# A change to a kernel

A Trainium2 kernel in raw Bass. Each change is traced through the code before it is run; then its result is given, and at the end why.

## The inputs

From the reference program:

~~~python
D_MODEL = 1024
BATCH = 1
SEQ = 1024
DEPTH = 1
MEM_LEN = 256
EPS = 1e-6
NEG = -1e30
MAX_POS_OFFSET = 4096
MLA_HEADS = 4
MLA_NOPE = 64
MLA_ROPE = 32
MLA_V = 64
MLA_Q_RANK = 192
MLA_KV_RANK = 128
MLA_OUT = MLA_HEADS * MLA_V
ROPE_THETA = 10000.0
LRU_WIDTH = 512
LRU_BLOCKS = 8
LRU_BLOCK = LRU_WIDTH // LRU_BLOCKS
CONV_W = 4
LRU_C = 8.0
DIFF_HEADS = 4
DIFF_DK = 32
DIFF_DV = 2 * DIFF_DK
DIFF_QK = DIFF_HEADS * 2 * DIFF_DK
DIFF_OUT = DIFF_HEADS * DIFF_DV
MIX_WIDTH = MLA_OUT + LRU_WIDTH + DIFF_OUT
IN_SPLITS = (
    MLA_Q_RANK,
    MLA_Q_RANK + MLA_KV_RANK,
    MLA_Q_RANK + MLA_KV_RANK + MLA_ROPE,
    MLA_Q_RANK + MLA_KV_RANK + MLA_ROPE + LRU_WIDTH,
    MLA_Q_RANK + MLA_KV_RANK + MLA_ROPE + 2 * LRU_WIDTH,
    MLA_Q_RANK + MLA_KV_RANK + MLA_ROPE + 2 * LRU_WIDTH + DIFF_QK,
    MLA_Q_RANK + MLA_KV_RANK + MLA_ROPE + 2 * LRU_WIDTH + 2 * DIFF_QK,
)
N_BUCKETS = 32
MAX_DIST = 128
CROSS_HEADS = 4
CROSS_DH = D_MODEL // CROSS_HEADS
~~~

The reference program's inputs, by name, type and shape:

~~~text
x: float32 [1, 1024, 1024]
mem: float32 [1, 256, 1024]
positions: int32 [1, 1024]
rel_bias: float32 [32, 4]
norm_mix: float32 [1, 1024]
w_in: float32 [1, 1024, 2144]
mla_q_norm: float32 [1, 192]
mla_w_uq: float32 [1, 192, 384]
mla_kv_norm: float32 [1, 128]
mla_w_ukv: float32 [1, 128, 512]
lru_conv_w: float32 [1, 4, 512]
lru_conv_b: float32 [1, 512]
lru_w_a: float32 [1, 8, 64, 64]
lru_b_a: float32 [1, 8, 64]
lru_w_x: float32 [1, 8, 64, 64]
lru_b_x: float32 [1, 8, 64]
lru_lambda: float32 [1, 512]
diff_lambda: float32 [1, 4, 32]
diff_norm: float32 [1, 64]
out_norm_mla: float32 [1, 256]
out_norm_lru: float32 [1, 512]
w_out: float32 [1, 1024, 1024]
norm_cross: float32 [1, 1024]
norm_mem: float32 [1, 1024]
w_cq: float32 [1, 1024, 1024]
w_ckv: float32 [1, 1024, 2048]
w_co: float32 [1, 1024, 1024]
norm_ffn: float32 [1, 1024]
peer_w_q: float32 [1, 1024, 1024]
peer_keys: float32 [1, 2, 128, 64]
peer_u: float32 [1, 16384, 1024]
peer_v: float32 [1, 16384, 1024]
norm_final: float32 [1024]
~~~

## The kernel

This version passes the check below. Parts that the changes do not touch are left out, as marked.

~~~python
import math
from contextlib import ExitStack
import concourse.bass as bass
import numpy as np
from concourse import mybir
F32 = mybir.dt.float32
I32 = mybir.dt.int32
U32 = mybir.dt.uint32
ALU = mybir.AluOpType
ACT = mybir.ActivationFunctionType
AX_X = mybir.AxisListType.X
P = 128
D = 1024
KT = D // P
SEQ = 1024
NB = SEQ // P
MEM = 256
# ... lines 18 to 20 left out
MLA_H, NOPE, ROPE, MLA_V = 4, 64, 32, 64
Q_RANK, KV_RANK = 192, 128
MLA_SCALE = 1.0 / math.sqrt(NOPE + ROPE)
ROPE_THETA = 10000.0
LRU_W, LRU_G, CONV_W = 512, 64, 4
LT = LRU_W // P
# ... lines 27 to 30 left out
CROSS_SCALE = 1.0 / math.sqrt(D // CROSS_H)
BUCKETS, MAX_DIST = 32, 128
HEADS, NKEYS, TOPK = 8, 128, 16
# ... lines 34 to 41 stand in the diff
MEM_SLICES = 4 * KT
BLOCK_SLICES = 2 * (IN_TILES + 4 * KT)
IN_SLICES = 2 * IN_TILES
CURVE = 2 * SEQ
PITCH = CURVE + P
_COLS = [("mix", KT), ("cross", KT), ("mem", KT), ("ffn", KT), ("qn", 2), ("kvn", 1), ("yn", KT), ("conv_w", CONV_W * LT),
         ("conv_b", LT), ("gate_b", 2 * LT), ("lam", LT), ("freq", 1), ("sign", 1)]
COL, N_COLS = {}, 0
# ... lines 50 to 222 left out
GATE_LAG = 1
DIAG_LAG = STEP + 2
SUM_LAG = STEP + 5
# ... lines 226 to 231 left out
NEAR = 4
# ... lines 233 to 236 left out
def program(nc, x, wstream, columns, w_uq, w_ukv, w_gates, keys_t, ffn_gain, final_gain, mem, positions, pos_cols,
            rel_bias, diff_lambda, peer_u, peer_v, out):
    with ExitStack() as ctx:
        def sb(name, shape, dt=F32):
            return ctx.enter_context(nc.sbuf_tensor(name, shape, dt))
        def pb(name, cols):
            return ctx.enter_context(nc.psum_tensor(name, [P, cols], F32))
        def sem(name):
            return ctx.enter_context(nc.semaphore(name))
        rows = sb("rows", [P, U_RING + V_RING, D])
        u_rows, v_rows = rows[:, 0:U_RING, :], rows[:, U_RING:U_RING + V_RING, :]
        w_ring = sb("w_ring", [P, W_RING, 2 * HALF])
        ident = sb("ident", [P, P])
        ones = sb("ones", [P, P])
# ... lines 251 to 263 stand in the diff
        x_next = sb("x_next", [P, D])
        x_cur = sb("x_cur", [P, D])
        xs = sb("xs", [P, D])
        hT = sb("hT", [P, KT, P])
        e0 = sb("e0", [P, D])
        e1 = sb("e1", [P, D])
        pT = sb("pT", [P, KT, P])
        bias_t = sb("bias_t", [P, 2, SEQ])
        x_in = bias_t[:, 1, :]
        feat_a = sb("feat_a", [P, KT * P])
        feat_b = sb("feat_b", [P, KT * P])
        conv_in = sb("conv_in", [P, LT, P + CONV_W - 1])
        h_last = sb("h_last", [P, LT])
        small = sb("small", [P, 128])
        gates_c = sb("gates_c", [P, 2 * LT])
        lru_c = sb("lru_c", [P, 2 * LT])
# ... lines 280 to 289 left out
        acts = sb("acts", [P, EXPERTS])
        coef = acts
        diag = sb("diag", [P, 4, P])
# ... lines 293 to 302 stand in the diff
        lru_x = e0[:, 0:512].rearrange("p (a t) -> p a t", a=LT)
        lru_a = e0[:, 512:1024].rearrange("p (a t) -> p a t", a=LT)
        lru_t = e1[:, 0:512].rearrange("p (a t) -> p a t", a=LT)
        lru_i = e1[:, 512:1024].rearrange("p (a t) -> p a t", a=LT)
        table = dots[:, 0:BUCKETS * DIFF_H]
        steps_t = acts[:, 0:(BUCKETS - 1) * DIFF_H]
        top_v = feat_b[:, 0:256].rearrange("p (a k) -> p a k", k=TOPK)
        top_i = feat_b[:, 256:512].bitcast(U32).rearrange("p (a k) -> p a k", k=TOPK)
        top_f = feat_b[:, 512:768].rearrange("p (a k) -> p a k", k=TOPK)
        best_v = feat_b[:, 768:896].rearrange("p (a k) -> p a k", k=TOPK)
        best_i = feat_b[:, 896:1024].bitcast(U32).rearrange("p (a k) -> p a k", k=TOPK)
        pick = pT[:, 0:4, :]
        pick_i = pT[:, 4:6, :].bitcast(U32)
        ids_next, g_next = pT[:, 6, :].bitcast(U32), pT[:, 7, :]
        mem_t = rows[:, 14:16, :].rearrange("p a (k m) -> p (a k) m", m=MEM)
        near = SEQ - P
# ... lines 319 to 328 left out
        ps_p = [pb("ps_p0", 512), pb("ps_p1", 512)]
        ps_s = pb("ps_s", D)
# ... lines 331 to 336 left out
        packed = nc.dram_tensor("packed", (BLOCK_SLICES // 2, P, 2 * HALF), F32, kind="Internal").ap()
        rope_d = nc.dram_tensor("rope_rows", (2, ROPE, SEQ), F32, kind="Internal").ap()
        cols_in, rows_in, pos_in, mem_in = sem("cols_in"), sem("rows_in"), sem("pos_in"), sem("mem_in")
        consts_in, g_handed = sem("consts_in"), sem("g_handed")
# ... lines 341 to 348 left out
        cleared = sem("cleared")
# ... lines 350 to 353 left out
        x_landed, rope_landed = sem("x_landed"), sem("rope_landed")
        bias_landed, bias_used = [sem("bias_landed0"), sem("bias_landed1")], sem("bias_used")
        handed = sem("handed")
# ... lines 357 to 364 stand in the diff
        s_ps, s_max, s_exp, w_done = sem("s_ps"), sem("s_max"), sem("s_exp"), sem("w_done")
        p_turned, pT_made, pv_ps = sem("p_turned"), sem("pT_made"), sem("pv_ps")
        y_made, y_turned, yT_made = sem("y_made"), sem("y_turned"), sem("yT_made")
        out_added = sem("out_added")
# ... lines 369 to 373 left out
        x_copied, gain_landed = sem("x_copied"), sem("gain_landed")
        ffn_spread, gain_spread = sem("ffn_spread"), sem("gain_spread")
        x_handed, ids_handed, v_ids_handed = sem("x_handed"), sem("ids_handed"), sem("v_ids_handed")
        u_landed = [sem(f"u_landed{i}") for i in range(U_RING)]
        v_landed = [sem(f"v_landed{i}") for i in range(V_RING)]
# ... lines 379 to 399 left out
        def bc(ap, shape):
            return ap.broadcast_to(shape)
# ... lines 402 to 456 left out
        def key_tiles(b):
            return 2 if isinstance(b, int) and b == 0 else wide[0]
# ... lines 459 to 467 left out
        def _(sp):
# ... lines 469 to 483 left out
            sp.dma_start(table[:, :], rel_bias.partition_broadcast(P)).then_inc(rows_in, 16)
            sp.dma_start(g_cur[:, 0:4 * DK], diff_lambda.partition_broadcast(P)).then_inc(rows_in, 16)
# ... lines 486 to 489 left out
            sp.dma_start(rows[:, 11, :].bitcast(I32), positions.partition_broadcast(P)).then_inc(pos_in, 16)
            sp.dma_start(pos_i[:, :], pos_cols).then_inc(pos_in, 16)
# ... lines 492 to 501 stand in the diff
                for c in range(2):
                    sp.wait_ge(pre["rope_done"], c + 1)
                    for a in range(4):
                        sp.dma_start(rope_d[c, :, a * 256:(a + 1) * 256], (cosines, sines)[c][a * ROPE:(a + 1) * ROPE, :])\
# ... lines 506 to 512 left out
            def store_rows():
# ... lines 514 to 516 left out
                with sp.If_eq(jumps, 0):
                    for reg, value in ((row_at, 0), (col_at, SEQ), (row_step, 0), (col_step, P)):
                        sp.reg_mov(reg, value)
                with sp.Else():
                    for reg, value in ((row_at, P), (col_at, 0), (row_step, P), (col_step, 0)):
                        sp.reg_mov(reg, value)
                    with sp.Fori(0, NB) as b:
                        for h in range(DIFF_H + 1):
                            sp.wait_ge(ones_made, 1)
                            sp.wait_ge(pre["band"], b * (DIFF_H + 1) + (h + 1))
                            sp.dma_start(bias_rows[h, bass.ds(b * P + P, P), 0:SEQ], rows[:, h, :]).then_inc(pre["stored"], 16)
# ... lines 528 to 533 left out
            def load_bias(b, h):
                turn = (h + 1) % (DIFF_H + 1)
                at, left = sp.snap(row_at, min_val=0, max_val=SEQ), sp.snap(col_at, min_val=0, max_val=SEQ)
# ... lines 537 to 547 left out
            def load_x(b):
                sp.wait_ge(ones_made, 1)
                ge(sp, bias_used, b * (DIFF_H + 1) - 1)
                sp.dma_start(x_in[:, :], x[bass.ds(b * P, P), :]).then_inc(x_landed, 16)
            def load_rope(b):
# ... lines 553 to 555 left out
                sp.dma_start(rope_t[NOPE:NOPE + ROPE, :, :],
                             rope_d[:, :, bass.ds(b * P, P)].rearrange("c r t -> r c t")).then_inc(rope_landed, 16)
# ... lines 558 to 618 left out
        def _(pool):
            pool.memset(ident[:, :], 0.0).then_inc(pool_step, 1)
# ... lines 621 to 623 left out
            pool.affine_select(out=ident[:, :], in_=ident[:, :], compare_op=ALU.not_equal, fill=1.0, base=0,
                               pattern=[[-1, P]], channel_multiplier=1).then_inc(consts_made, 1)
            pool.iota(counted.bitcast(I32), [[1, BUCKETS // 2 + 1]], base=0, channel_multiplier=0).then_inc(consts_made, 1)
            for k, start in enumerate(bucket_starts() + [3.0e38]):
                if k >= BUCKETS // 2:
                    pool.memset(limits[:, k + 1:k + 2], start).then_inc(pre["limits"], 1)
# ... lines 630 to 636 stand in the diff
                pool.memset(curve[h][:, SEQ:CURVE], NEG).then_inc(pre["blank"], 1)
            waited = dict.fromkeys((u_used, ids_handed, v_ids_handed), 0)
            def wait_next(semaphore):
                waited[semaphore] += 1
                pool.wait_ge(semaphore, waited[semaphore])
            def gather_u(b, j):
                wait_next(u_used)
                slot = row_slot(b, j, U_RING)
                pool.indirect_dma_start(u_rows[:, slot, :], None, peer_u,
                                        bass.IndirectOffsetOnAxis(ap=ids_u[:, j:j + 1], axis=0)).then_inc(u_landed[slot], 16)
            def gather_v(b, j):
                slot = row_slot(b, j, V_RING)
                before = b * EXPERTS + j - V_RING
# ... lines 650 to 656 left out
                pool.indirect_dma_start(v_rows[:, slot, :], None, peer_v,
                                        bass.IndirectOffsetOnAxis(ap=ids[:, j:j + 1], axis=0)).then_inc(v_landed[slot], 16)
# ... lines 659 to 672 left out
            def bias_of(add, wait, dist, mask, dst, heads):
# ... lines 674 to 688 left out
            with pool.Else():
# ... lines 690 to 705 left out
                pool.iota(ahead.bitcast(I32), [[1, SEQ]], base=0, channel_multiplier=-1).then_inc(ahead_made, 1)
# ... lines 707 to 737 left out
        def _(pe):
# ... lines 739 to 757 left out
            def mem_piece(i):
                if i == 0:
                    pe.wait_ge(pre["memT"], 2 * MT)
                if i < 2 * KT:
# ... lines 762 to 765 left out
                    at = (f // 2) % 2 * HALF + (f % 2) * MEM
                    for k in range(4):
                        kt = 4 * half + k
                        ins = pe.matmul(ps_sum[:, at:at + MEM], w[:, k, :], mem_t[:, kt, :], start=(kt == 0), stop=(kt == KT - 1))
                else:
                    n, kt = divmod(i - 2 * KT, KT)
# ... lines 772 to 793 left out
            def col_tile(b, i, dst, lhs=hT, second=None):
                for half in range(2):
# ... lines 796 to 798 left out
                    for k in range(4):
                        kt = 4 * half + k
                        ins = pe.matmul(dst, w[:, k, :], lhs[:, kt, :], start=(kt == 0), stop=(kt == KT - 1))
                    ins.then_inc(w_used, 1)
            def project(b, g, first, n):
                for i in range(n):
# ... lines 805 to 809 left out
                    dst = ps_p[g % 2][:, i * P:(i + 1) * P]
                    if g < 4:
                        col_tile(b, first + i, dst)
                    else:
                        for half in range(2):
                            w = block_slice(b, 2 * (first + i) + half).rearrange("p (k c) -> p k c", k=4)
                            for k in range(4):
                                kt = 4 * half + k
# ... lines 818 to 830 stand in the diff
                pe.wait_ge(gain_landed, 16)
                pe.wait_ge(kv_out, 2 * b + 2)
                pe.wait_ge(lat_n, b + 1)
                spread(gain_line, gain_spread)
# ... lines 835 to 843 left out
            def latents(b):
                pe.wait_ge(lat_sq, b + 1)
                ge(pe, handed, b)
                sq = pT
                pe.matmul(ps_lat[:, 0:P], ones[:, :], sq[:, 0, :], start=True, stop=False)
                pe.matmul(ps_lat[:, 0:P], ones[0:64, :], sq[0:64, 1, :], start=False, stop=True)
                pe.matmul(ps_lat[:, P:2 * P], ones[:, :], sq[:, 2, :], start=True, stop=True).then_inc(lat_sum, 1)
            def mla_up(b):
                pe.wait_ge(lat_n, b + 1)
                pe.wait_ge(proj_out[3], b + 1)
                for h in range(MLA_H):
                    dst = ps_p[1][:, h * P:(h + 1) * P]
                    pe.matmul(dst, wuq[:, 0, h * P:(h + 1) * P], latent_n[:, 0, :], start=True, stop=False)
# ... lines 857 to 864 stand in the diff
            def gates(b):
                pace.part(0.1)
                pe.wait_ge(conv_done, b + 1)
                pe.wait_ge(kv_out, 2 * b + 2)
# ... lines 869 to 875 stand in the diff
                pe.wait_ge(lru_sq, b + 1)
                for i in range(LT):
                    ins = pe.matmul(ps_p[0][:, 0:P], ones[:, :], lru_t[:, i, :], start=(i == 0), stop=(i == LT - 1))
                ins.then_inc(lru_sum, 1)
            def turn_p(b, m, src):
                for g, (t0, t1, bank) in enumerate(turn_groups(b)):
                    if g and key_tiles(b) > 4:
                        pe.wait_ge(pT_made, 16 * b + (2 * m + 1))
                    for t in range(t0, t1):
                        ins = pe.transpose(bank[:, (t - t0) * P:(t - t0 + 1) * P], src[:, t * P:(t + 1) * P], ident[:, :])
                    ins.then_inc(p_turned, 1)
            def key_spans(b):
                n = key_tiles(b) * P
                return [(c, min(c + 512, n)) for c in range(0, n, 512)]
            def scores(b, n):
# ... lines 891 to 897 stand in the diff
                        ins = pe.matmul(ps_s[:, c0:c1], q_diff[r:r + DK, half // 4, :], k_diff[r:r + DK, half // 4, c0:c1],
                                        start=True, stop=True)
                ins.then_inc(s_ps, 1)
            def values(b, m, bank, v, h):
                pe.wait_ge(pT_made, 16 * b + (2 * m + 2))
                for t in range(key_tiles(b)):
                    ins = pe.matmul(bank[:, h * DV:(h + 1) * DV], pT[:, t, :], v[:, t, h * DV:(h + 1) * DV],
                                    start=(t == 0), stop=(t == key_tiles(b) - 1))
                ins.then_inc(pv_ps, 1)
            def mla(b, h):
# ... lines 908 to 913 stand in the diff
                    scores(b, 0)
                scores(b, h + 1)
# ... lines 916 to 921 left out
                values(b, h, mla_o, v_mla, h)
            def diff(b, h):
# ... lines 924 to 929 left out
                turn_p(b, MLA_H + h, e0)
                pace.part(0.85)
                values(b, MLA_H + h, diff_o, v_diff, h)
# ... lines 933 to 940 left out
            def row_product(b, first, lhs, norm, made, count):
                for n in range(2):
                    for kt in range(KT):
# ... lines 944 to 950 left out
                        pe.matmul(ps_s[:, n * 512:(n + 1) * 512], lhs[:, kt, :], w, start=(kt == 0), stop=(kt == KT - 1)).then_inc(w_used, 1)
# ... lines 952 to 972 left out
            def cross_mix(b):
                pace.part(0.3)
                pe.wait_ge(c_norm, b + 1)
                for g in range(2):
                    for k in range(4):
                        ins = pe.transpose(ps_p[g][:, k * P:(k + 1) * P], e0[:, (4 * g + k) * P:(4 * g + k + 1) * P], ident[:, :])
# ... lines 979 to 981 left out
                for f in range(KT):
                    for m in range(MT):
                        ins = pe.matmul(ps_p[f // 4][:, (f % 4) * P:(f % 4 + 1) * P], mem_v[:, m, f * P:(f + 1) * P],
                                        pT[:, 2 * (f // 2) + m, :], start=(m == 0), stop=(m == MT - 1))
# ... lines 986 to 989 left out
            def peer_scores(b):
                pe.wait_ge(q_out, 4 * b + 4)
                for g in range(2):
                    pe.wait_ge(out_added, 4 * b + 4)
# ... lines 994 to 1001 stand in the diff
                "join": join, "mix_out": mix_out, "norm_cross": lambda b: norm(b, 1),
                "cross_q": lambda b: queries(b, 0, 25), "cross_scores": cross_scores, "cross_mix": cross_mix,
# ... lines 1004 to 1013 left out
            def add_row(bp, p):
                bp, j = row_of(bp, p, SUM_LAG)
                if j is not None and not on_vector(j):
                    n = sum_index(j)
                    pe.wait_ge(diag_made, bp * SUM_ROWS + n + 1)
                    slot = row_slot(bp, j, V_RING)
                    pe.wait_ge(v_landed[slot], row_landings(bp, j, V_RING))
                    if j == 0:
                        ge(pe, fin_sum, bp)
                    for c in range(2):
                        ins = pe.matmul(ps_sum[:, c * 512:(c + 1) * 512], diag[:, n % 4, :], v_rows[:, slot, c * 512:(c + 1) * 512],
                                        start=(n == 0), stop=(n == SUM_ROWS - 1), skip_group_check=True)
# ... lines 1026 to 1030 left out
                project(0, 0, 0, 3)
                curves()
            def second_project():
# ... lines 1034 to 1043 stand in the diff
                              "mla_up": lambda b: first_up(), "mla_0": lambda b: first_mla()}, 0)
            for pace.body, (first, last, wide[0]) in enumerate(LOOPS):
                if first == 2:
# ... lines 1047 to 1053 left out
            spread(gain_line, gain_spread)
# ... lines 1055 to 1057 left out
        def _(act):
            def copy(dst, src, scale=1.0):
                return act.activation(dst, src, ACT.Copy, scale=scale)
# ... lines 1061 to 1073 left out
            def out_curves():
                act.wait_ge(pre["curve_ps"], 1)
                for h in range(DIFF_H):
                    copy(curve[h][:, 0:near], bc(h_cur[:, h * P:h * P + 1], [P, near]))
                    copy(curve[h][:, near:SEQ], h_cur[:, h * P:(h + 1) * P]).then_inc(pre["curve"], 1)
            def early_exps():
                act.wait_ge(pre["abs"], 1)
                act.activation(small[:, 12:12 + LT], small[:, 8:8 + LT], ACT.Exp, scale=-1.0).then_inc(pre["exp"], 1)
                act.wait_ge(pre["lamsum"], 1)
                act.activation(lam_t[:, 2:4], lam_t[:, 0:2], ACT.Exp).then_inc(pre["lamexp"], 1)
            def spread_angles():
                act.wait_ge(cols_in, 16)
                at, own = slice(COL["freq"], COL["freq"] + 2), slice(NOPE, NOPE + ROPE)
                for a in (0, 1, 3):
                    copy(cols[a * ROPE:(a + 1) * ROPE, at], cols[own, at]).then_inc(pre["spread"], 1)
# ... lines 1089 to 1097 left out
            def opening(p):
                for i in pieces(p - 1):
# ... lines 1100 to 1105 left out
                    elif i in (3 * KT, 4 * KT):
                        n = i // KT - 3
                        act.wait_ge(w_used, IN_SLICES + 2 * KT + KT * (n + 1))
                        for t in range(MT):
                            copy(mem_v[:, t, n * 512:(n + 1) * 512], ps_sum[:, t * 512:(t + 1) * 512]).then_inc(pre["v_out"], 1)
            def project_0(b):
                pace.part(1)
                act.wait_ge(w_used, products(b, 6))
                copy(latent.rearrange("p a t -> p (a t)"), ps_p[0][:, 0:3 * P])
                copy(k_swap[NOPE:NOPE + ROPE, :], ps_p[0][96:128, P:2 * P]).then_inc(proj_out[0], 1)
            def project_1(b):
                pace.part(1)
                act.wait_ge(w_used, products(b, 14))
                copy(q_diff.rearrange("p a t -> p (a t)"), ps_p[1][:, 0:2 * P], DIFF_SCALE)
                copy(k_diff[:, :, bass.ds(b * P, P)], ps_p[1][:, 2 * P:4 * P].rearrange("p (a t) -> p a t", a=2)).then_inc(proj_out[1], 1)
            def project_2(b):
                pace.part(1)
                act.wait_ge(w_used, products(b, 22))
                copy(conv_in[:, :, CONV_W - 1:], ps_p[0][:, :].rearrange("p (a t) -> p a t", a=LT)).then_inc(proj_out[2], 1)
            def project_3(b):
# ... lines 1126 to 1128 left out
                act.activation(gelu_g.rearrange("p a t -> p (a t)"), ps_p[1][:, :], ACT.Gelu).then_inc(proj_out[3], 1)
            def project_4(b):
                pace.part(1)
                act.wait_ge(w_used, products(b, 34))
                copy(v_diff[:, bass.ds(b, 1), :].rearrange("p a c -> p (a c)"), ps_p[0][:, 0:2 * P]).then_inc(proj_out[4], 1)
# ... lines 1134 to 1147 stand in the diff
                        ins = act.activation(dst[:, i, :], ps_p[a][:, i * P:(i + 1) * P], ACT.Tanh,
                                             bias=gates_c[:, a * LT + i:a * LT + i + 1], scale=0.5)
                    ins.then_inc(gate_out, 1)
                act.wait_ge(gate_out, 2 * b + 2)
                for i in range(LT):
                    act.activation(lru_a[:, i, :], lru_t[:, i, :], ACT.Exp, bias=lru_c[:, i:i + 1], scale=lru_c[:, i:i + 1])
                for i in range(LT):
                    ins = act.activation(lru_t[:, i, :], lru_t[:, i, :], ACT.Tanh, bias=lru_c[:, LT + i:LT + i + 1],
                                         scale=lru_c[:, LT + i:LT + i + 1])
# ... lines 1157 to 1160 left out
            def exp_scores(b, n, buf):
                act.wait_ge(s_max, 12 * b + n + 1)
                keys_n = key_tiles(b) * P
                act.activation(buf[:, 0:keys_n], buf[:, 0:keys_n], ACT.Exp, bias=small[:, 32 + n:33 + n],
                               accum_out=small[:, 48 + n:49 + n]).then_inc(s_exp, 1)
            def out_pT(b, m):
                for g, (t0, t1, bank) in enumerate(turn_groups(b)):
                    act.wait_ge(p_turned, 16 * b + (2 * m + g + 1))
                    copy(pT[:, t0:t1, :].rearrange("p a t -> p (a t)"), bank[:, 0:(t1 - t0) * P]).then_inc(pT_made, 1)
# ... lines 1170 to 1180 left out
            def queries(b, n):
                for g in range(2):
                    pace.part((g + 1) / 2)
                    act.wait_ge(w_used, products(b, (50, 82)[n] + 8 * (g + 1)))
                    copy(feat_a[:, g * 512:(g + 1) * 512], ps_p[g][:, :], CROSS_SCALE if n == 0 else 1.0).then_inc(q_out, 1)
# ... lines 1186 to 1191 left out
            def cross_mix(b):
                pace.part(0.6)
                for g in range(2):
                    act.wait_ge(c_turned, 2 * b + g + 1)
                    copy(pT[:, 4 * g:4 * g + 4, :].rearrange("p a t -> p (a t)"), ps_p[g][:, :]).then_inc(c_pT, 1)
                pace.part(1)
                for g in range(2):
                    act.wait_ge(co_ps, 2 * b + g + 1)
                    copy(feat_b[:, g * 512:(g + 1) * 512], ps_p[g][:, :]).then_inc(co_out, 1)
            def peer_scores(b):
                act.wait_ge(rooted, b + 1)
                for g in range(2):
                    act.wait_ge(k_ps, 2 * b + g + 1)
                    copy((e0, e1)[g][:, :], ps_s[:, :], small[:, 105:106]).then_inc(k_out, 1)
# ... lines 1206 to 1221 left out
            def position(bp, p):
                if p % STEP == STEP - 1 and p < EXPERTS:
                    s = p // STEP
                    act.wait_ge(u_used, bp * EXPERTS + (U_RING + (s + 1) * STEP))
# ... lines 1226 to 1231 left out
                if j is not None and not on_vector(j):
# ... lines 1233 to 1236 left out
                    act.activation(diag[:, n % 4, :], ident[:, :], ACT.Copy, scale=coef[:, j:j + 1]).then_inc(diag_made, 1)
# ... lines 1238 to 1241 left out
            def store_out(bp):
                act.wait_ge(ones_made, 1)
                act.wait_ge(fin_made, bp + 1)
                act.dma_start(out[bass.ds(bp * P, P), :], x_cur[:, :]).then_inc(fin_stored, 16)
# ... lines 1246 to 1271 left out
        def _(dve):
# ... lines 1273 to 1297 left out
            def first_columns():
                dve.memset(ones[:, :], 1.0).then_inc(ones_made, 1)
# ... lines 1300 to 1302 left out
                dve.tensor_tensor(lam4, col("lam", 0, LT), neg4, ALU.max).then_inc(pre["abs"], 1)
                dve.wait_ge(pre["abs"], 1)
            def buckets():
# ... lines 1306 to 1316 left out
                for h in range(DIFF_H):
                    dve.tensor_scalar(on_diag[:, h, :], ident[:, :], by_away[:, h:h + 1], None, ALU.mult).then_inc(pre["on_diag"], 1)
# ... lines 1319 to 1325 left out
            def gain_mem():
                for t in range(MT):
                    dve.wait_ge(pre["turned"], t + 1)
                    for g in range(2):
                        dve.tensor_tensor(mem_t[:, 4 * g:4 * g + 4, t * P:(t + 1) * P],
                                          (ps_sum, ps_s)[t][:, g * 512:(g + 1) * 512].rearrange("p (a t) -> p a t", a=4),
                                          bc(col("mem", 4 * g, 4).unsqueeze(2), [P, 4, P]), ALU.mult).then_inc(pre["memT"], 1)
# ... lines 1333 to 1408 left out
            def gain_x(b, n, g):
                dve.wait_ge(turned, 6 * b + 2 * n + g + 1)
                dve.tensor_tensor((hT, pT, hT)[n][:, 4 * g:4 * g + 4, :], ps_p[g][:, :].rearrange("p (a t) -> p a t", a=4),
                                  bc(col(("mix", "cross", "ffn")[n], 4 * g, 4).unsqueeze(2), [P, 4, P]), ALU.mult).then_inc(hT_made, 1)
# ... lines 1413 to 1418 left out
            def latents(b):
                dve.wait_ge(proj_out[0], b + 1)
                dve.tensor_tensor(pT[:, 0:3, :], latent, latent, ALU.mult).then_inc(lat_sq, 1)
                pace.part(0.7)
                dve.wait_ge(lat_sum, b + 1)
                steps.note(dve.tensor_scalar(pT[:, 3, :], ps_lat[:, 0:P], 1.0 / Q_RANK, EPS, ALU.mult, ALU.add))
                run(dve.tensor_scalar(pT[:, 4, :], ps_lat[:, P:2 * P], 1.0 / KV_RANK, EPS, ALU.mult, ALU.add))
                flat = pT[:, :, :].rearrange("p a t -> p (a t)")
                rsqrt(flat[:, 5 * P:7 * P], flat[:, 3 * P:5 * P], flat[:, 0:2 * P])
                dve.scalar_tensor_tensor(latent_n[:, 0, :], latent[:, 0, :], col("qn", 0), pT[:, 5, :], ALU.mult, ALU.mult)
                dve.scalar_tensor_tensor(latent_n[0:64, 1, :], latent[0:64, 1, :], col("qn", 1)[0:64, :], pT[0:64, 5, :],
                                         ALU.mult, ALU.mult)
                dve.scalar_tensor_tensor(latent_n[:, 2, :], latent[:, 2, :], col("kvn"), pT[:, 6, :], ALU.mult, ALU.mult)\
                   .then_inc(lat_n, 1)
            def mla_up(b):
                rr = slice(NOPE, NOPE + ROPE)
# ... lines 1435 to 1442 stand in the diff
                dve.wait_ge(up_q, b + 1)
                steps.note(dve.scalar_tensor_tensor(straight, ps_p[1][rr, :].rearrange("p (a t) -> p a t", a=MLA_H), MLA_SCALE, cos,
# ... lines 1445 to 1451 stand in the diff
                    steps.note(dve.tensor_scalar(lru_x[:, i, :], conv_in[:, i, 0:P], col("conv_w", i), col("conv_b", i),
                                                 ALU.mult, ALU.add))
                for k in range(1, CONV_W):
                    steps.settle(dve)
                    for i in range(LT):
                        steps.note(dve.scalar_tensor_tensor(lru_x[:, i, :], conv_in[:, i, k:k + P], col("conv_w", k * LT + i),
                                                            lru_x[:, i, :], ALU.mult, ALU.add))
                dve.tensor_copy(conv_in[:, :, 0:CONV_W - 1], conv_in[:, :, P:P + CONV_W - 1]).then_inc(conv_done, 1)
            def gates(b):
                pace.part(0.1)
                dve.wait_ge(gate_out, 2 * b + 2)
                run(dve.scalar_tensor_tensor(lru_i, lru_i, 1.0, lru_x, ALU.add, ALU.mult))
                pace.part(0.3)
                dve.wait_ge(decay_out, b + 1)
                run(dve.tensor_tensor(lru_x, lru_a, lru_a, ALU.mult))
                dve.scalar_tensor_tensor(lru_t, lru_x, 1.0, lru_t, ALU.add, ALU.mult).then_inc(root_in, 1)
# ... lines 1468 to 1470 left out
                for i in range(LT):
                    steps.note(dve.tensor_tensor_scan(lru_x[:, i, :], lru_a[:, i, :], lru_i[:, i, :], h_last[:, i:i + 1],
# ... lines 1473 to 1520 left out
            def join(b):
# ... lines 1522 to 1540 left out
                dve.tensor_tensor(o, o, bc(small[:, 96:100].unsqueeze(2), [P, DIFF_H, DV]), ALU.mult).then_inc(y_made, 1)
# ... lines 1542 to 1547 left out
            def add_out(b, first, norm):
                for n in range(2):
# ... lines 1550 to 1553 left out
                    dve.wait_ge(w_used, products(b, first + KT * (n + 1)))
                    dve.tensor_tensor(x_next[:, n * 512:(n + 1) * 512], x_next[:, n * 512:(n + 1) * 512],
                                      ps_s[:, n * 512:(n + 1) * 512], ALU.add).then_inc(out_added, 1)
# ... lines 1557 to 1583 left out
            def top(b, g):
                pace.part(0.2)
                wait_more(dve, k_out, keys_waited, 1)
                at = range(8 * g, 8 * g + 8)
                top16([top_v[:, a, :] for a in at], [top_i[:, a, :] for a in at],
                      [(e0, e1)[g][:, k * NKEYS:(k + 1) * NKEYS] for k in range(8)], 0.2, 1.0)
            def choose(b, g):
# ... lines 1591 to 1598 left out
                for i0, i1, n in ((0, NEAR, TOPK), (NEAR, TOPK, NEAR)):
                    at, shape = NEAR * i0 * (TOPK // NEAR), [P, 4, i1 - i0, n]
# ... lines 1601 to 1607 left out
                if g:
                    dve.tensor_tensor(g3, best_v[:, :, :], bc(best_v[:, :, 0:1], [P, HEADS, TOPK]), ALU.subtract).then_inc(g_arg, 1)
# ... lines 1610 to 1619 left out
                for c in range(2):
# ... lines 1621 to 1623 left out
                    run(dve.tensor_tensor(pairs, bc(place.unsqueeze(3), wide_shape),
                                          bc(iota_f[:, :].unsqueeze(1).unsqueeze(1), wide_shape), ALU.is_equal))
                    pace.part(0.58 + 0.25 * c)
                    run(dve.tensor_tensor(pairs, pairs, bc(tf[:, hs, c, :].unsqueeze(2), wide_shape), ALU.mult))
                    pace.part(0.66 + 0.25 * c)
                    run(dve.tensor_reduce(found, pairs, AX_X, ALU.add))
                run(dve.scalar_tensor_tensor(ids_next[:, c4], pick[:, 2, c4], float(NKEYS), pick[:, 3, c4], ALU.mult, ALU.add))
# ... lines 1631 to 1636 left out
                run(dve.tensor_tensor(g3, g3, bc(small[:, 114:114 + HEADS].unsqueeze(2), [P, HEADS, TOPK]), ALU.mult))
            def hand_first_ids(b):
                if not (isinstance(b, int) and b == 0):
                    dve.wait_ge(v_used, (b - 1) * SUM_ROWS + (sum_index(FIRST) + SUM_SLOTS))
# ... lines 1641 to 1647 stand in the diff
                dve.scalar_tensor_tensor(h_cur[:, :], x_next[:, :], small[:, 105:106], ps_s[:, :], ALU.mult, ALU.mult)\
                   .then_inc(handed, 1)
                dve.wait_ge(handed, b + 1)
# ... lines 1651 to 1670 left out
            def multiply_row(bp, p):
                slot = row_slot(bp, p, U_RING)
                dve.wait_ge(u_landed[slot], row_landings(bp, p, U_RING))
                row = u_rows[:, slot, :]
                dve.tensor_tensor_reduce(row, h_cur[:, :], row, 1.0, 0.0, ALU.mult, ALU.add, dots[:, p:p + 1]).then_inc(u_used, 1)
            def position(bp, p):
# ... lines 1677 to 1687 left out
                at, j = row_of(bp, p, SUM_LAG)
                if j is not None and on_vector(j):
                    slot = row_slot(at, j, V_RING)
                    dve.wait_ge(v_landed[slot], row_landings(at, j, V_RING))
                    dve.wait_ge(v_added, at * (EXPERTS // SHARE) + j // SHARE + ADD_SLOTS)
                    dve.wait_ge(coef_made, at * STEPS + (j // STEP + 1))
                    dve.scalar_tensor_tensor(x_cur[:, :], v_rows[:, slot, :], coef[:, j:j + 1], x_cur[:, :], ALU.mult, ALU.add)\
                       .then_inc(v_added, 1)
                at, last = row_of(bp, p, GATE_LAG + 1)
                if last is not None and last % STEP == STEP - 1:
                    s = last // STEP
                    dve.wait_ge(acts_made, at * STEPS + s + 1)
                    if s == 0:
                        dve.wait_ge(g_handed, at + 1)
# ... lines 1702 to 1717 left out
            dve.nop().then_inc(u_used, U_RING)
            dve.nop().then_inc(v_added, ADD_SLOTS)
            def first_latents():
# ... lines 1721 to 1727 left out
                dve.wait_ge(cleared, 2)
# ... lines 1729 to 1749 left out
def kernel(x, mem, positions, rel_bias, norm_mix, w_in, mla_q_norm, mla_w_uq, mla_kv_norm, mla_w_ukv, lru_conv_w, lru_conv_b,
# ... lines 1751 to 1760 left out
    def swapped(w):
        return np.concatenate([w[..., ROPE // 2:], w[..., :ROPE // 2]], axis=-1)
    w = A(w_in)[0]
    at = np.cumsum([0, Q_RANK, KV_RANK, ROPE, LRU_W, LRU_W, 256, 256, 256])
# ... lines 1765 to 1769 left out
    columns = np.zeros((P, N_COLS), np.float32)
# ... lines 1771 to 1791 left out
    w_gates = np.zeros((P, 2, LT, P), np.float32)
# ... lines 1793 to 1797 left out
    keys_t = np.zeros((P, 2 * NKEYS), np.float32)
    keys_t[0:64, 0:NKEYS] = pk[0].T
    keys_t[64:128, NKEYS:] = pk[1].T
    ins = {
        "x": A(x)[0], "wstream": wstream, "columns": columns, "w_uq": w_uq, "w_ukv": w_ukv, "w_gates": w_gates, "keys_t": keys_t,
        "ffn_gain": A(norm_ffn)[0], "final_gain": A(norm_final), "mem": A(mem)[0], "positions": A(positions)[0],
        "pos_cols": A(positions)[0].reshape(NB, P).T,
        "rel_bias": A(rel_bias).reshape(-1), "diff_lambda": A(diff_lambda)[0].reshape(-1), "peer_u": A(peer_u)[0],
        "peer_v": A(peer_v)[0],
    }
    ins = {k: np.ascontiguousarray(v) for k, v in ins.items()}
# ... lines 1809 to 1814 left out
~~~

## The check

Each version is built for the chip and then run in the instruction-level simulator with its race detector on. The run must end, and the outputs must be finite and agree with the reference within bounds. A version can fail by a data race, a semaphore race, a deadlock, NaN or inf, wrong values, a read of memory that it has not written, or a refusal by the build. The simulator fills memory that was never written with NaN and refuses most reads of bytes that still belong to an earlier tile.

## Change 1, to the kernel above

~~~diff
--- before.py
+++ after.py
@@ -34,8 +34,8 @@
 EXPERTS = HEADS * TOPK
 HALF = 512
 W_RING = 4
-U_RING = 9
-V_RING = 9
+U_RING = 10
+V_RING = 10
 STEP = 8
 STEPS = EXPERTS // STEP
 IN_TILES = 17
@@ -251,13 +251,12 @@
         cols = sb("cols", [P, N_COLS])
         wuq = sb("wuq", [P, 2, MLA_H * P])
         wukv = sb("wukv", [P, 2, MLA_H * NOPE])
-        wgate = sb("wgate", [P, 2, LT, P])
-        keys = sb("keys", [P, 2 * NKEYS])
+        wgate = sb("wgate", [P, 2, LT, LRU_G])
+        keys = sb("keys", [P, NKEYS])
         mem_k = sb("mem_k", [P, KT, MEM])
         mem_v = sb("mem_v", [P, MT, D])
-        k_lines = sb("k_lines", [P, MLA_H, SEQ])
-        k_mla = k_lines[0:NOPE + ROPE, :, :]
-        ffn_line, gain_line = k_lines[96:97, 0, :], k_lines[96:97, 1, :]
+        k_nope = sb("k_nope", [P, MLA_H // 2, SEQ])
+        k_turned = sb("k_turned", [P, 2 * P])
         v_mla = sb("v_mla", [P, NB, MLA_H * MLA_V])
         k_diff = sb("k_diff", [P, 2, SEQ])
         v_diff = sb("v_diff", [P, NB, DIFF_H * DV])
@@ -293,10 +292,12 @@
         out_stat = sb("out_stat", [P, 8])
         rope_t = wuq[:, 1, 0:2 * P].rearrange("p (c t) -> p c t", c=2)
         k_swap = wuq[:, 1, 2 * P:3 * P]
+        ffn_line, gain_line = wuq[96:96 + KT, 1, 0:P], wuq[96:96 + KT, 1, P:2 * P]
         latent = feat_a[:, 0:3 * P].rearrange("p (a t) -> p a t", a=3)
         latent_n = feat_a[:, 3 * P:6 * P].rearrange("p (a t) -> p a t", a=3)
         q_diff = feat_a[:, 6 * P:8 * P].rearrange("p (a t) -> p a t", a=2)
-        q_mla = feat_b[:, 0:4 * P].rearrange("p (a t) -> p a t", a=4)
+        q_nope_t = latent[:, 0::2, :]
+        q_turned = feat_b[:, 0:4 * P].rearrange("p (a t) -> p a t", a=4)
         gelu_g = feat_b[:, 4 * P:8 * P].rearrange("p (a t) -> p a t", a=4)
         feat_q = feat_a[:, :].rearrange("p (a t) -> p a t", a=KT)
         cross_oT = feat_b[:, :].rearrange("p (a t) -> p a t", a=KT)
@@ -357,8 +358,8 @@
         squared, rooted, scaled, turned, hT_made = (sem(n) for n in ("squared", "rooted", "scaled", "turned", "hT_made"))
         proj_out = [sem(f"proj_out{g}") for g in range(5)]
         lat_sq, lat_sum, lat_n = sem("lat_sq"), sem("lat_sum"), sem("lat_n")
-        up_q, up_k, up_v, q_swap, q_nope, q_rope, k_rope, kv_out = (sem(n) for n in (
-            "up_q", "up_k", "up_v", "q_swap", "q_nope", "q_rope", "k_rope", "kv_out"))
+        up_q, up_k, up_v, q_swap, q_nope, q_rope, q_spread, k_rope, kv_out = (sem(n) for n in (
+            "up_q", "up_k", "up_v", "q_swap", "q_nope", "q_rope", "q_spread", "k_rope", "kv_out"))
         conv_done, gate_ps, gate_out, decay_out, root_in, root_out = (sem(n) for n in (
             "conv_done", "gate_ps", "gate_out", "decay_out", "root_in", "root_out"))
         lru_sq, lru_sum, lru_done = sem("lru_sq"), sem("lru_sum"), sem("lru_done")
@@ -492,10 +493,12 @@
             sp.dma_start(wuq[:, 0, :], w_uq[:, 0, :]).then_inc(consts_in, 16)
             sp.dma_start(wuq[0:Q_RANK - P, 1, :], w_uq[0:Q_RANK - P, 1, :]).then_inc(consts_in, 16)
             sp.dma_start(wukv[:, :, :], w_ukv).then_inc(consts_in, 16)
-            sp.dma_start(wgate[:, :, :, :], w_gates).then_inc(consts_in, 16)
-            sp.dma_start(keys[:, :], keys_t).then_inc(consts_in, 16)
-            sp.dma_start(ffn_line, ffn_gain.partition_broadcast(1)).then_inc(consts_in, 16)
-            sp.dma_start(gain_line, final_gain.partition_broadcast(1)).then_inc(gain_landed, 16)
+            for h in (0, LRU_G):
+                sp.dma_start(wgate[h:h + LRU_G, :, :, :], w_gates[h:h + LRU_G, :, :, h:h + LRU_G]).then_inc(consts_in, 16)
+            for k in range(2):
+                sp.dma_start(keys[64 * k:64 * k + 64, :], keys_t[64 * k:64 * k + 64, k * NKEYS:(k + 1) * NKEYS]).then_inc(consts_in, 16)
+            sp.dma_start(ffn_line, ffn_gain.rearrange("(k c) -> k c", c=P)).then_inc(consts_in, 16)
+            sp.dma_start(gain_line, final_gain.rearrange("(k c) -> k c", c=P)).then_inc(gain_landed, 16)
             jumps = sp.alloc_register("jumps_sp")
             row_at, col_at, row_step, col_step = (sp.alloc_register(n) for n in ("row_at", "col_at", "row_step", "col_step"))
             def store_rope():
@@ -630,7 +633,7 @@
             pool.memset(conv_in[:, :, 0:CONV_W - 1], 0.0).then_inc(cleared, 1)
             pool.memset(h_last[:, :], 0.0).then_inc(cleared, 1)
             pool.wait_ge(pre["flag"], 1)
-            for t in (k_mla[:, :, P:], k_diff[:, :, P:], v_mla[:, 1:, :], v_diff[:, 1:, :]):
+            for t in (k_nope[:, :, P:], k_turned[0:ROPE, P:], k_diff[:, :, P:], v_mla[:, 1:, :], v_diff[:, 1:, :]):
                 pool.memset(t, 0.0).then_inc(cleared, 1)
             pool.memset(curve[DIFF_H][:, 0:SEQ], 0.0).then_inc(pre["blank"], 1)
             for h in range(DIFF_H, -1, -1):
@@ -818,13 +821,13 @@
                                 ins = pe.matmul(dst, hT[:, kt, :], w[:, k, :], start=(kt == 0), stop=(kt == KT - 1))
                             ins.then_inc(w_used, 1)
             def spread(line, signal):
-                for c in range(2):
-                    ins = pe.matmul(ps_s[:, c * HALF:(c + 1) * HALF], ones[96:97, :], line[:, c * HALF:(c + 1) * HALF],
-                                    start=True, stop=True)
+                for kt in range(KT):
+                    one = bc(ident[96:96 + KT, 96 + kt:97 + kt], [KT, P])
+                    ins = pe.matmul(ps_s[:, kt * P:(kt + 1) * P], one, line, start=True, stop=True)
                 ins.then_inc(signal, 1)
             def spread_ffn(b):
                 if isinstance(b, int) and b == 0:
-                    pe.wait_ge(consts_in, 96)
+                    pe.wait_ge(consts_in, 128)
                 pe.wait_ge(k_out, 2 * b + 2)
                 spread(ffn_line, ffn_spread)
             def spread_gain(b):
@@ -857,8 +860,8 @@
                     ins = pe.matmul(dst, wuq[0:64, 1, h * P:(h + 1) * P], latent_n[0:64, 1, :], start=False, stop=True)
                 ins.then_inc(up_q, 1)
                 pe.wait_ge(proj_out[4], b + 1)
-                for h in range(MLA_H):
-                    ins = pe.matmul(ps_p[0][0:NOPE, h * P:(h + 1) * P], wukv[:, 0, h * NOPE:(h + 1) * NOPE], latent_n[:, 2, :],
+                for i in range(MLA_H // 2):
+                    ins = pe.matmul(ps_p[0][:, i * P:(i + 1) * P], wukv[:, 0, i * P:(i + 1) * P], latent_n[:, 2, :],
                                     start=True, stop=True)
                 ins.then_inc(up_k, 1)
                 pe.matmul(ps_up, latent_n[:, 2, :], wukv[:, 1, :], start=True, stop=True).then_inc(up_v, 1)
@@ -869,7 +872,9 @@
                 pe.wait_ge(q_rope, b + 1)
                 for a in range(2):
                     for i in range(LT):
-                        ins = pe.matmul(ps_p[a][:, i * P:(i + 1) * P], wgate[:, a, i, :], lru_x[:, i, :], start=True, stop=True)
+                        for h in (0, LRU_G):
+                            ins = pe.matmul(ps_p[a][h:h + LRU_G, i * P:(i + 1) * P], wgate[h:h + LRU_G, a, i, :],
+                                            lru_x[h:h + LRU_G, i, :], start=True, stop=True)
                     ins.then_inc(gate_ps, 1)
             def recur(b):
                 pace.part(0.5)
@@ -891,7 +896,13 @@
                 ge(pe, s_max, 12 * b + n)
                 for c0, c1 in key_spans(b):
                     if n < MLA_H:
-                        ins = pe.matmul(ps_s[:, c0:c1], q_mla[0:NOPE + ROPE, n, :], k_mla[:, n, c0:c1], start=True, stop=True)
+                        r = NOPE * (n % 2)
+                        pe.matmul(ps_s[:, c0:c1], q_nope_t[r:r + NOPE, n // 2, :], k_nope[r:r + NOPE, n // 2, c0:c1],
+                                  start=True, stop=False, skip_group_check=True)
+                        for at in range(c0, c1, 2 * P):
+                            r, end = ROPE * (at // (2 * P)), min(at + 2 * P, c1)
+                            ins = pe.matmul(ps_s[:, at:end], q_turned[r:r + ROPE, n, :], k_turned[r:r + ROPE, 0:end - at],
+                                            start=False, stop=True, skip_group_check=True)
                     else:
                         half = n - MLA_H
                         r = DK * (half % 4)
@@ -908,6 +919,7 @@
                 if h == 0:
                     pe.wait_ge(q_nope, b + 1)
                     pe.wait_ge(q_rope, b + 1)
+                    pe.wait_ge(q_spread, b + 1)
                     pe.wait_ge(k_rope, b + 1)
                     pe.wait_ge(kv_out, 2 * b + 2)
                     ge(pe, fin_made, b - 1)
@@ -994,8 +1006,10 @@
                     if g:
                         pe.wait_ge(k_out, 2 * b + 1)
                     for h in range(4):
-                        ins = pe.matmul(ps_s[:, h * 2 * NKEYS:(h + 1) * 2 * NKEYS], feat_q[:, 4 * g + h, :], keys[:, :],
-                                        start=True, stop=True)
+                        for k in range(2):
+                            at = (2 * h + k) * NKEYS
+                            ins = pe.matmul(ps_s[:, at:at + NKEYS], feat_q[64 * k:64 * k + 64, 4 * g + h, :],
+                                            keys[64 * k:64 * k + 64, :], start=True, stop=True)
                     ins.then_inc(k_ps, 1)
             front = {
                 "norm_mix": turn_scaled, "latents": latents, "mla_up": mla_up, "gates": gates, "recur": recur,
@@ -1034,10 +1048,10 @@
                 project(0, 1, 3, 4)
                 turn_mem()
             def first_up():
-                pe.wait_ge(consts_in, 96)
+                pe.wait_ge(consts_in, 128)
                 mla_up(0)
             def first_mla():
-                pe.wait_ge(cleared, 6)
+                pe.wait_ge(cleared, 7)
                 mla(0, 0)
             pace = Pace(add_row, opening, TENSOR_STOPS)
             pace.run(front | {"project_0": lambda b: first_project(), "project_1": lambda b: second_project(),
@@ -1134,14 +1148,20 @@
             def mla_up(b):
                 act.wait_ge(up_q, b + 1)
                 copy(e1[NOPE:NOPE + ROPE, 0:512], ps_p[1][96:128, :]).then_inc(q_swap, 1)
-                copy(q_mla[0:NOPE, :, :].rearrange("p a t -> p (a t)"), ps_p[1][0:NOPE, :], MLA_SCALE).then_inc(q_nope, 1)
+                heads = ps_p[1][0:NOPE, :].rearrange("p (a t) -> p a t", a=MLA_H)
+                copy(q_nope_t[0:NOPE, :, :], heads[:, 0::2, :], MLA_SCALE)
+                copy(q_nope_t[NOPE:2 * NOPE, :, :], heads[:, 1::2, :], MLA_SCALE).then_inc(q_nope, 1)
                 act.wait_ge(up_k, b + 1)
-                copy(k_mla[0:NOPE, :, bass.ds(b * P, P)], ps_p[0][0:NOPE, :].rearrange("p (a t) -> p a t", a=MLA_H)).then_inc(kv_out, 1)
+                copy(k_nope[:, :, bass.ds(b * P, P)], ps_p[0][:, 0:2 * P].rearrange("p (a t) -> p a t", a=2)).then_inc(kv_out, 1)
                 act.wait_ge(up_v, b + 1)
                 copy(v_mla[:, bass.ds(b, 1), :].rearrange("p a c -> p (a c)"), ps_up).then_inc(kv_out, 1)
             def gates(b):
                 pace.part(0.1)
                 act.wait_ge(q_rope, b + 1)
+                for g in range((key_tiles(b) + 1) // 2):
+                    if g != NOPE // ROPE:
+                        ins = copy(q_turned[g * ROPE:(g + 1) * ROPE, :, :], q_turned[NOPE:NOPE + ROPE, :, :])
+                ins.then_inc(q_spread, 1)
                 for a, dst in ((0, lru_t), (1, lru_i)):
                     act.wait_ge(gate_ps, 2 * b + a + 1)
                     for i in range(LT):
@@ -1435,8 +1455,8 @@
                 dve.wait_ge(rope_landed, 16 * b + 16)
                 steps.note(dve.tensor_tensor(pT[rr, 3, :], latent[rr, 1, :], rope_t[rr, 0, :], ALU.mult))
                 run(dve.tensor_tensor(pT[rr, 4, :], k_swap[rr, :], rope_t[rr, 1, :], ALU.mult))
-                dve.tensor_tensor(k_mla[rr, :, bass.ds(b * P, P)], bc(pT[rr, 3:4, :], [ROPE, MLA_H, P]),
-                                  bc(pT[rr, 4:5, :], [ROPE, MLA_H, P]), ALU.add).then_inc(k_rope, 1)
+                place_k = k_turned[b // 2 * ROPE:(b // 2 + 1) * ROPE, b % 2 * P:(b % 2 + 1) * P]
+                dve.tensor_tensor(place_k, pT[rr, 3, :], pT[rr, 4, :], ALU.add).then_inc(k_rope, 1)
                 cos, sin = (bc(rope_t[rr, c:c + 1, :], [ROPE, MLA_H, P]) for c in range(2))
                 straight = e1[rr, 512:1024].rearrange("p (a t) -> p a t", a=MLA_H)
                 swapped = e1[rr, 0:512].rearrange("p (a t) -> p a t", a=MLA_H)
@@ -1445,7 +1465,7 @@
                                                     ALU.mult, ALU.mult))
                 dve.wait_ge(q_swap, b + 1)
                 run(dve.scalar_tensor_tensor(swapped, swapped, MLA_SCALE, sin, ALU.mult, ALU.mult))
-                dve.tensor_tensor(q_mla[rr, :, :], straight, swapped, ALU.add).then_inc(q_rope, 1)
+                dve.tensor_tensor(q_turned[rr, :, :], straight, swapped, ALU.add).then_inc(q_rope, 1)
             def conv(b):
                 dve.wait_ge(proj_out[2], b + 1)
                 for i in range(LT):
@@ -1641,7 +1661,7 @@
                 dve.tensor_copy(ids_u[:, 0:FIRST], ids_next[:, 0:FIRST]).then_inc(ids_handed, 1)
             def hand_ids(b):
                 if isinstance(b, int) and b == 0:
-                    dve.wait_ge(consts_in, 96)
+                    dve.wait_ge(consts_in, 128)
                 dve.wait_ge(u_used, b * EXPERTS + U_RING)
                 dve.tensor_copy(ids_u[:, FIRST:], ids_next[:, FIRST:]).then_inc(ids_handed, 1)
                 dve.wait_ge(ffn_spread, b + 1)
~~~

### Trace

**1. Diff in order.**
- U_RING and V_RING go 9→10, so `rows` grows to 20 slots.
- `wgate` halves, `keys` halves, and `k_lines` becomes `k_nope` and `k_turned`.
- `ffn_line` and `gain_line` move to wuq[96:104, 1, 0:256]; `q_nope_t` views latent slots 0 and 2; `q_turned` replaces `q_mla`.
- `q_spread` is added.
- The constant DMAs are split and the `consts_in` waits go 96→128.
- Pool memsets: five tensors, and the `cleared` wait goes 6→7.
- PE: `spread`, `mla_up`, `gates`, `scores`, `mla` and `peer_scores` change.
- ACT: `mla_up` and `gates` change. DVE: `place_k` and the `q_turned` write change.

**2. Space.** `rows` gains 2·4096 = 8192 B per partition. `wgate` loses 2048 and `keys` 512. `k_lines` was 16384; `k_nope` 8192 plus `k_turned` 1024 replace it, a loss of 7168. The net is −1536 B, so it fits if the old one did. Three semaphores are added; the full count is not printed.

**3. Counts.** `consts_in`: wuq twice, wukv, two wgate halves, two keys halves and ffn_line make 8·16 = 128. `gain_landed` still gets one DMA of 16. `cleared`: conv_in, h_last and five loop memsets make 7. All match.

**4. The gain lines.** Does anything else write wuq[96:104, 1, 0:256]? The weight DMA fills rows 0:64, rope lands in `rope_t[NOPE:NOPE + ROPE, :, :]`, rows 64:96, and `k_swap` is written at 64:96. Rows 96:104 are free. In `spread`, the stationary operand is column 96+kt of ident on rows 96:104, broadcast to 128 columns. It is 1 only in row kt, so ps_s[:, kt·128:…] gets line kt, gain element kt·128+c. K = 8 at base 96 stays in the last row group. Correct values.

**5. Up projection.** wukv columns i·128.. hold heads 2i and 2i+1, so ps_p[0] partitions 0:64 are head 2i and 64:128 head 2i+1. `k_nope` takes both. For head 3, `scores` uses r = 64, index 1. ACT puts heads 0, 2 in `q_nope_t[0:64]` and 1, 3 in 64:128 at indices 0 and 1. The two sides agree.

**6. Is latent still live when ACT overwrites slots 0 and 2?** DVE reads them to form latent_n, ending in `lat_n`; PE's up_q waits on `lat_n`; ACT waits on `up_q`. DVE's later rope reads take `latent[rr, 1, :]`, slot 1, which is untouched. `0::2` of three slots selects exactly 0 and 2. The next full feat_a write is `queries`, after attention, where q_diff in the same buffer needed the same protection.

**7. Rope scores.** Block b writes k_turned group b//2, columns (b%2)·128. b = 0: group 0, columns 0:128. b = 3: group 1, 128:256. b = 7: partitions 96:128, 128:256. For keys at = 512, `scores` picks r = 64, and at = 768 picks r = 96. Both operands start at r.
The plain slice on b needs b to be an integer. Pool's `waited[semaphore] += 1` counts in Python, and `u_landed[slot]` with a ring of 10 against 128 rows per block needs a Python slot that changes with b. Together they point to unrolled blocks.

**8. Are unwritten k_turned tiles read?** Only `k_turned[0:ROPE, P:]` is cleared. At b = 0, key_tiles = 2 reads group 0 columns 0:256, covered. At b = 2, a width of 3 reads group 1 columns 0:128, written; a width of 4 would read columns 128:256 of partitions 32:64, never written. The LOOPS widths are left out. Printed hints favour exact widths: `(key_tiles(b) + 1) // 2` and `min(at + 2 * P, c1)` only matter for odd widths, and the two groups of `turn_p` explain why block 0 is given 2. This stays a risk.

**9. q_turned copies.** DVE writes partitions 64:96. ACT copies to groups 0, 1, 3 as needed: width 2 gives g = 0, width 5 gives g = 0, 1, width 8 gives g = 0, 1, 3. `ins` is always bound, and is the last copy; the ACT queue is strict FIFO. PE waits on `q_spread`, b+1. ACT issues these before waiting on `gate_ps`, and they need only `q_rope`, so no cycle forms. Columns 0:512 of feat_b do not touch gelu_g at 512:1024. ACT starts after `q_rope`, which is behind DVE's earlier feat_b reads.

**10. PSUM accumulation.** The nope matmul starts a span of at most 512 columns, one bank, and sets its bits. Each rope matmul then covers a disjoint 256-column piece with start=False and adds once. Values are right.
The row groups differ: K = 64 at 0 or 64, then K = 32 at 0, 32, 64 or 96, in the same bank. `peer_scores` also writes one bank from rows 0:64 and 64:128. The Trainium skill's PSUM page says different row tiles must not write one bank at the same time and that a collision is an error on silicon. No semaphore separates these. The matmuls share one PE queue, which the TensorE page gives as starting and completing in program order; whether the simulator flags overlapping row tiles is not shown. A residual risk of a bank conflict.

**11. Gates and keys.** Weight blocks [0:64] and [64:128] are the diagonal LRU groups of 64; the output partitions follow h. Each key half multiplies its own 64 query rows into (2h+k)·128, the old column order. The dropped products were against zeros.

**12. WAR on k_turned.** Block 1 writes columns 128:256 of group 0, which block 0 read as zeros. DVE's block 0 work consumes those scores before its block 1 write. Pool's clear precedes them through `pe.wait_ge(cleared, 7)`.

**13. Rings.** The initial increment of `u_used` uses U_RING, and `row_slot` and `row_landings` take the ring. mem_t at 14:16 and positions at 11 now fall in V slots 4, 5 and 1, used in the opening before block 0's ids exist. The V waits at lines 650 to 656 are left out.

**14. Weighing.** No certain fault appears. The riskiest access is k_turned beyond partition 32, closed for exact widths by `place_k` with `k_rope`; next is the row-group sharing of a bank. The forecast is that the version passes, with an unwritten read or a bank conflict as the likeliest ways to be wrong.

Verdict before the run: it passes the check (chance of passing: 69 in 100).

### Result

The version failed with a data race.

~~~text
PsumBankConflict: PSUM bank conflict (core 0): PE WRITE(ps_s) and the earlier PE WRITE(ps_s) both use PSUM bank 4, partitions 0-31, and nothing orders them: the earlier instruction is PE instruction #555 and engine PE is only synchronized with PE instructions through #554. PSUM collision: two Tensor Engine matmuls from different row tiles (stationary operands at SBUF partitions 0 and 64, tiling mode 64x128) write the same PSUM bank quadrant (partitions 0-127 and 0-127) without ordering. The PE array runs different row tiles of one tiling mode concurrently; on trn2 this is NRT error 1004 (PSUM_COLLISION) at 4 or more fp32 columns per matmul and silently wrong sums at 1-2 columns.
Prior Instruction I-11389 :  PE Matmult wait:S[out_added]>=4 out=[dt.float32@ps_s_set:[[1024, 128], [1, 128]]] in=[dt.float32@keys_set:[[128, 64], [1, 128]], dt.float32@feat_a_set:[[1024, 64], [1, 128]]] start_tensor_calc=True stop_tensor_calc=True tile_size=(64, 128) tile_position=(0, 0) 
Current Instruction I-11390 :  PE Matmult out=[dt.float32@ps_s_set+128:[[1024, 128], [1, 128]]] in=[dt.float32@keys_set+8192:[[128, 64], [1, 128]], dt.float32@feat_a_set+65536:[[1024, 64], [1, 128]]] start_tensor_calc=True stop_tensor_calc=True tile_size=(64, 128) tile_position=(64, 0) 
~~~

## Trying a fix

Step 10 found it: I-11389 at row 0 and I-11390 at row 64, both 64x128, are `peer_scores` halves in bank 4. From four-tile widths, `scores` repeats it with rope rows 0/32 and 64/96. Each bank needs one row tile per mode.

~~~diff
--- before.py
+++ after.py
@@ -257,5 +257,5 @@
         mem_v = sb("mem_v", [P, MT, D])
         k_nope = sb("k_nope", [P, MLA_H // 2, SEQ])
-        k_turned = sb("k_turned", [P, 2 * P])
+        k_turned = sb("k_turned", [P, 4 * P])
         v_mla = sb("v_mla", [P, NB, MLA_H * MLA_V])
         k_diff = sb("k_diff", [P, 2, SEQ])
@@ -634,5 +634,6 @@
             pool.memset(h_last[:, :], 0.0).then_inc(cleared, 1)
             pool.wait_ge(pre["flag"], 1)
-            for t in (k_nope[:, :, P:], k_turned[0:ROPE, P:], k_diff[:, :, P:], v_mla[:, 1:, :], v_diff[:, 1:, :]):
+            for t in (k_nope[:, :, P:], k_turned[0:ROPE, P:], k_turned[ROPE:2 * ROPE, :], k_diff[:, :, P:], v_mla[:, 1:, :],
+                      v_diff[:, 1:, :]):
                 pool.memset(t, 0.0).then_inc(cleared, 1)
             pool.memset(curve[DIFF_H][:, 0:SEQ], 0.0).then_inc(pre["blank"], 1)
@@ -900,8 +901,7 @@
                         pe.matmul(ps_s[:, c0:c1], q_nope_t[r:r + NOPE, n // 2, :], k_nope[r:r + NOPE, n // 2, c0:c1],
                                   start=True, stop=False, skip_group_check=True)
-                        for at in range(c0, c1, 2 * P):
-                            r, end = ROPE * (at // (2 * P)), min(at + 2 * P, c1)
-                            ins = pe.matmul(ps_s[:, at:end], q_turned[r:r + ROPE, n, :], k_turned[r:r + ROPE, 0:end - at],
-                                            start=False, stop=True, skip_group_check=True)
+                        r = ROPE * (c0 // (4 * P))
+                        ins = pe.matmul(ps_s[:, c0:c1], q_turned[r:r + ROPE, n, :], k_turned[r:r + ROPE, 0:c1 - c0],
+                                        start=False, stop=True, skip_group_check=True)
                     else:
                         half = n - MLA_H
@@ -1008,5 +1008,5 @@
                     for h in range(4):
                         for k in range(2):
-                            at = (2 * h + k) * NKEYS
+                            at = (4 * k + h) * NKEYS
                             ins = pe.matmul(ps_s[:, at:at + NKEYS], feat_q[64 * k:64 * k + 64, 4 * g + h, :],
                                             keys[64 * k:64 * k + 64, :], start=True, stop=True)
@@ -1052,5 +1052,5 @@
                 mla_up(0)
             def first_mla():
-                pe.wait_ge(cleared, 7)
+                pe.wait_ge(cleared, 8)
                 mla(0, 0)
             pace = Pace(add_row, opening, TENSOR_STOPS)
@@ -1159,5 +1159,5 @@
                 pace.part(0.1)
                 act.wait_ge(q_rope, b + 1)
-                for g in range((key_tiles(b) + 1) // 2):
+                for g in range((key_tiles(b) + 3) // 4):
                     if g != NOPE // ROPE:
                         ins = copy(q_turned[g * ROPE:(g + 1) * ROPE, :, :], q_turned[NOPE:NOPE + ROPE, :, :])
@@ -1456,5 +1456,5 @@
                 steps.note(dve.tensor_tensor(pT[rr, 3, :], latent[rr, 1, :], rope_t[rr, 0, :], ALU.mult))
                 run(dve.tensor_tensor(pT[rr, 4, :], k_swap[rr, :], rope_t[rr, 1, :], ALU.mult))
-                place_k = k_turned[b // 2 * ROPE:(b // 2 + 1) * ROPE, b % 2 * P:(b % 2 + 1) * P]
+                place_k = k_turned[b // 4 * ROPE:(b // 4 + 1) * ROPE, b % 4 * P:(b % 4 + 1) * P]
                 dve.tensor_tensor(place_k, pT[rr, 3, :], pT[rr, 4, :], ALU.add).then_inc(k_rope, 1)
                 cos, sin = (bc(rope_t[rr, c:c + 1, :], [ROPE, MLA_H, P]) for c in range(2))
@@ -1607,5 +1607,5 @@
                 at = range(8 * g, 8 * g + 8)
                 top16([top_v[:, a, :] for a in at], [top_i[:, a, :] for a in at],
-                      [(e0, e1)[g][:, k * NKEYS:(k + 1) * NKEYS] for k in range(8)], 0.2, 1.0)
+                      [(e0, e1)[g][:, k * NKEYS:(k + 1) * NKEYS] for k in (0, 4, 1, 5, 2, 6, 3, 7)], 0.2, 1.0)
             def choose(b, g):
                 hs = slice(4 * g, 4 * g + 4)
~~~

Key half 0 fills one bank and half 1 the other; `top` reads them back in head order. Each 512-key score span now has one rope matmul from one row tile. `k_turned` grows 1024 bytes, leaving the change 512 below the old total. The extra clear makes `cleared` reach 8 and covers padded widths. Mixed 64-row and 32-row modes already ran in block 0. Left-out readers of `e0` and `e1`, or another late fault, remain risks. Chance of passing: 77 in 100.

The patched version failed with a data race.

~~~text
RaceCondition: Serialization hazard (Pool instruction with Q7 core 2 writing SBUF partitions 32-47 then Pool instruction with Q7 core 0 writing SBUF partitions 32-47): the earlier instruction is Pool instruction #29 and engine Pool is only synchronized with Pool instructions through #26 when the current instruction issues; two Q7 cores both reading, or both writing, the same 16 SBUF partitions at the same time can corrupt data and hang the Pool engine (seen on trn2 hardware). Make the Pool engine wait for the earlier instruction's completion before it issues the current one.
Earlier instruction:
I-1754 :  PL Memset wait:S[pre_flag]>=1 out=[dt.float32@k_nope_set+128:[[2048, 128], [1024, 2], [1, 896]]] mode=Const constant=0  update:S[cleared]++1
Current instruction:
I-1756 :  PL Memset out=[dt.float32@k_turned_set+16384:[[512, 32], [1, 512]]] mode=Const constant=0  update:S[cleared]++1
~~~

### A second try, on top of the first

The run no longer reports the bank conflict; a second fault shows, brought in by the first patch. Its extra clear `k_turned[ROPE:2 * ROPE, :]` starts at partition 32. Q7 cores are counted from the operand's start partition, so in I-1756 core 0 writes partitions 32-47. In I-1754, the `k_nope` clear from partition 0, core 2 writes them. Pool is synchronized only through #26, and I-1754 is #29, so both cores can write those partitions at once. The following `k_diff` clear would meet the same hazard. A repair has to start every clear at partition 0, or wait on both sides of the odd one. Widening the first clear to `k_turned[0:2 * ROPE, P:]` gives each core its usual partitions; `cleared` then returns to seven.

~~~diff
--- before.py
+++ after.py
@@ -634,6 +634,5 @@
             pool.memset(h_last[:, :], 0.0).then_inc(cleared, 1)
             pool.wait_ge(pre["flag"], 1)
-            for t in (k_nope[:, :, P:], k_turned[0:ROPE, P:], k_turned[ROPE:2 * ROPE, :], k_diff[:, :, P:], v_mla[:, 1:, :],
-                      v_diff[:, 1:, :]):
+            for t in (k_nope[:, :, P:], k_turned[0:2 * ROPE, P:], k_diff[:, :, P:], v_mla[:, 1:, :], v_diff[:, 1:, :]):
                 pool.memset(t, 0.0).then_inc(cleared, 1)
             pool.memset(curve[DIFF_H][:, 0:SEQ], 0.0).then_inc(pre["blank"], 1)
@@ -1052,5 +1051,5 @@
                 mla_up(0)
             def first_mla():
-                pe.wait_ge(cleared, 8)
+                pe.wait_ge(cleared, 7)
                 mla(0, 0)
             pace = Pace(add_row, opening, TENSOR_STOPS)
~~~

All `k_turned` clears now start at partition 0, so each core keeps the partitions it had in the neighbouring clears. Two clears before the loop and five in it give seven, as PE waits. Columns 0:128 of the second group are not cleared, but block 4 writes them first; only a width above four tiles before block 4 would read them unwritten. The widths are left out, as are late blocks' faults, so some risk stays. Chance of passing: 80 in 100.

The patched version passed the check.

The pass bears out both causes; it did not test each hunk alone, and the patched version was not run on a chip. The run before it stopped in the opening clears, ahead of any `peer_scores`, so only the last run tested the bank repair. The patch cures both faults with no added wait. It gives up `k_turned`'s 256-column packing, 1024 bytes per partition. "From four-tile widths" is false: `range(c0, c1, 2 * P)` gives rows 0/32 from three tiles, and rows 64/96 only from seven. "Each bank needs one row tile per mode" is too strict: ordered writes, and writes to different quadrants, may share a bank. Nor does a repair have to start every clear at partition 0 or wait: another engine could make the odd clear. That `top` alone reads `e0` and `e1` in key order rested on left-out lines. `if g != NOPE // ROPE` is now always true.

## Why change 1 failed

The deciding rule is in the Trainium skill's PSUM page: different row tiles of one tiling mode may not write one bank × quadrant at the same time, and software must order them. Before the change, every matmul on `keys` or `k_mla` started at partition 0, so these scores had no second row tile. A chip would be harmed: the page reports a hardware error or wrong sums.

The second fault's rule is that Pool cores are counted from the operand's start partition; clears from partition 0 give neighbouring instructions the same split.

The trace in hindsight. Step 10 went wrong. It noted that no semaphore separates the row tiles, then downgraded this to "A residual risk", citing PE program order. In-order completion does not keep matmuls apart: the TensorE page shows different row tiles starting about 4 ns apart and running together. The loop `for k in range(2):`, with no wait inside, settled it before the run.

Step 10 also lumped together pairs that differ. The nope and rope matmuls have K = 64 and K = 32, so different tiling modes; the patched version keeps that pair and passes. Rope against rope at two row groups in one bank was the second case to single out; the patched version lacks it.

Step 11 checked only values for the key halves. The gates pair it covers writes disjoint output partitions, hence different quadrants, and stays in the patched version.

Step 8's risk of an unwritten read was not tested: the first run stopped in block 0, and the patched version stores and clears `k_turned` differently. Step 14's "No certain fault appears" is false: the `peer_scores` conflict needs no unseen width and should have been ranked first.

To carry over. When a matmul is split into pieces whose operands start at different partitions, check whether pieces of one tiling mode write the same PSUM bank and quadrant with no semaphore between them. Disjoint columns and PE program order do not make that safe; disjoint output quadrants do. When a Pool instruction is added or its start partition moves, check that it and an unsynchronized neighbour do not make two different Q7 cores both read, or both write, the same 16 partitions.
